# A change to a kernel

A Trainium2 kernel in raw Bass. Each change is traced through the code before it is run; then its result is given, and at the end why.

## The inputs

From the reference program:

~~~python
D_MODEL = 1024
BATCH = 1
SEQ = 256
DEPTH = 1
N_MIXERS = 2
N_ATTN_LAYERS = (DEPTH + N_MIXERS - 1) // N_MIXERS
N_FOURIER_LAYERS = DEPTH // N_MIXERS
N_DIFF_HEADS = 8
DIFF_HEAD_DIM = D_MODEL // N_DIFF_HEADS // 2
DIFF_V_DIM = 2 * DIFF_HEAD_DIM
Q_BLOCK = 128
N_FOURIER_GROUPS = 4
FOURIER_GROUP_DIM = D_MODEL // N_FOURIER_GROUPS
N_EXPERT_GROUPS = 4
EXPERTS_PER_GROUP = 4
N_EXPERTS = N_EXPERT_GROUPS * EXPERTS_PER_GROUP
EXPERT_TOP_K = 2
D_EXPERT = D_MODEL // 2
N_ADA = 6
ADA_INIT_SCALE = 0.5
EPS = 1e-6
N_ATTN_HEADS = 8
ATTN_HEAD_DIM = 64
KV_LATENT = 256
N_IDX_HEADS = 8
IDX_HEAD_DIM = 32
TOPK_MAX = 256
N_RWKV_HEADS = 8
RWKV_HEAD_DIM = 64
DECAY_LORA = 64
AAA_LORA = 64
GATE_LORA = 160
N_GROUPS = 4
EXPERTS_PER_GROUP_2 = 8
N_EXPERTS_2 = N_GROUPS * EXPERTS_PER_GROUP_2
D_EXPERT_2 = 512
TOP_K_EXPERTS = 2
NORM_EPS = 1e-6
GN_EPS = 64e-5
ATTN_W = N_ATTN_HEADS * ATTN_HEAD_DIM
RWKV_W = N_RWKV_HEADS * RWKV_HEAD_DIM
IDX_Q_W = N_IDX_HEADS * IDX_HEAD_DIM
def setup_inputs(seed=0):
    out = dict(first_inputs(seed))
    for name, value in second_inputs(seed + 1).items():
        if name != "x":
            out[name + "_2"] = value
    return out
def setup_inputs(seed=0):
    import zlib
    import numpy as np
    out = dict(_drawn_inputs(seed))
    spreads = {}
    factors = {'norm_mix': 6.666,
     'norm_ffn': 4.158,
     'attn_lam_q1': 3.155,
     'attn_lam_k1': 102.712,
     'attn_lam_q2': 6.639,
     'attn_lam_k2': 8.0,
     'attn_subln': 4.716,
     'router_group_b': 8.0,
     'router_expert_b': 7.964,
     'mix_norm_g_2': 4.313,
     'kv_norm_g_2': 28.621,
     'q_norm_g_2': 30.375,
     'k_norm_g_2': 32.938,
     'rwkv_w2_2': 5.41,
     'rwkv_a0_2': 7.459,
     'rwkv_k_k_2': 200.0,
     'rwkv_k_a_2': 8.0,
     'rwkv_ln_w_2': 200.0,
     'rwkv_ln_b_2': 197.439,
     'moe_norm_g_2': 14.388,
     'router_expert_bias_2': 32.474,
     'rwkv_w0_2': 2.686}
    for name, (base, spread) in spreads.items():
        noise = np.random.default_rng([zlib.crc32(name.encode()), seed]).standard_normal(out[name].shape)
        drawn = base * np.exp(spread * noise) if base else spread * noise
        out[name] = __import__('jax').numpy.asarray(drawn.astype(out[name].dtype))
    for name, factor in factors.items():
        out[name] = (out[name] * factor).astype(out[name].dtype)
    return out
~~~

## The kernel

This version passes the check below. Parts that the changes do not touch are left out, as marked.

~~~python
import math
from contextlib import ExitStack
import numpy as np
import concourse.bass as bass
from concourse import mybir
F32 = mybir.dt.float32
I32 = mybir.dt.int32
ALU = mybir.AluOpType
ACT = mybir.ActivationFunctionType
X = mybir.AxisListType.X
P = 128
S = 256
# ... lines 13 to 32 left out
def build(nc, inp, out, debug=None, until=99):
    ctx = ExitStack()
    with ctx:
# ... lines 36 to 38 left out
        def sem(name):
            if name not in sems:
                sems[name] = nc.alloc_semaphore(name)
            return sems[name]
# ... lines 43 to 71 left out
        before = sb("before", P)
# ... lines 73 to 94 left out
        def cell(i, kc=8, w=512):
            return ring[:, i * CELL:i * CELL + kc * w].rearrange("p (c n) -> p c n", c=kc)
        def w_cols(ap, a, b):
            return ap[:, a:b].rearrange("(c p) n -> p c n", p=P)
# ... lines 99 to 112 left out
        def load_perm(sp):
            vectors = (inp["norm_ffn"][0], inp["ada_b"][0, 3 * D:4 * D], inp["ada_b"][0, 4 * D:5 * D],
                       inp["moe_norm_g_2"][0], inp["ada_b_2"][0, 3 * D:4 * D], inp["ada_b_2"][0, 4 * D:5 * D])
# ... lines 116 to 136 left out
        def load_ada(sp, pieces_):
            for i in pieces_:
                if ada_earlier(i):
                    sp.wait_ge(sem(f"ada_used{ada_turn(i)}"), ada_earlier(i))
                if i < FIRST_ADA:
                    sp.dma_start(first_slot(i), inp["ada_w"][0][i * P:(i + 1) * P, 0:2 * D]).then_inc(sem(f"ada_loaded{i}"), 16)
                else:
                    sp.dma_start(side_slot(i), ada_source(inp["ada_w"][0], i // 4, i % 4)).then_inc(
# ... lines 145 to 166 left out
        def load_ada2(sp, k):
# ... lines 168 to 170 left out
            sp.dma_start(ada2_at(k), inp["ada_w_2"][0][k * P:(k + 1) * P, 2 * D:6 * D]).then_inc(sem(f"ada2_loaded{k % 2}"), 16)
# ... lines 172 to 191 left out
        def load_gate_bias(sp, dst):
            for i, m in enumerate((2, 5)):
                sp.dma_start(dst[:, i * D:(i + 1) * D], inp["ada_b_2"][0:1, m * D:(m + 1) * D]).then_inc(sem("g2_bias"), 16)
# ... lines 195 to 247 left out
            if apart:
                root(0)
                square(1)
            else:
                square(1)
                root(0)
            root(1)
        def rms_vector(v, n, t, out3, weight=None, name="xn_ready", perm=False):
            v.wait_ge(sem("ssq"), NT * n + t + 1)
            v.tensor_scalar(small[:, 10 + t:11 + t], small[:, 8 + t:9 + t], 1.0 / D, EPS, ALU.mult, ALU.add).then_inc(
                sem("ms_done"), 1)
            v.wait_ge(sem("root"), NT * n + t + 1)
            v_step(v.reciprocal(small[:, 14 + t:15 + t], small[:, 12 + t:13 + t]))
            if perm:
                ins = v.tensor_scalar(out3[:, t, :].rearrange("p (c q) -> p c q", c=KC),
                                      x3[:, t, :].rearrange("p (q c) -> p c q", c=KC),
                                      small[:, 14 + t:15 + t], None, ALU.mult)
            elif weight is None:
                ins = v.tensor_scalar(out3[:, t, :], x3[:, t, :], small[:, 14 + t:15 + t], None, ALU.mult)
            else:
                ins = v.scalar_tensor_tensor(out3[:, t, :], x3[:, t, :], small[:, 14 + t:15 + t], weight,
                                             ALU.mult, ALU.mult)
            ins.then_inc(sem(name), 1)
        def hT_tensor(pe, n, t):
            pe.wait_ge(sem("xn_ready"), NT * n + t + 1)
            for c in range(KC):
                o = (c % 2) * S + t * P
                last = pe.transpose(ps[4 + c // 2][:, o:o + P], xn3[:, t, c * P:(c + 1) * P], ident[:, :])
                if c % 2 and t == NT - 1:
                    last.then_inc(sem("hT_psum"), 1)
        def hT_args(n, c):
            m = 2 * (n % 2) * KC
            o = (c % 2) * S
            return hT[:, c, :], ps[4 + c // 2][:, o:o + S], modc[:, m + c:m + c + 1], modc[:, m + KC + c:m + KC + c + 1]
        HT_VECTOR, HT_SCALAR = (0, 1, 4, 5), (2, 3, 6, 7)
        def hT_vector(v, n):
            v.wait_ge(sem("modc_ready"), n + 1)
            for c in HT_VECTOR:
                v.wait_ge(sem("hT_psum"), 4 * n + c // 2 + 1)
                dst, src, scale, shift = hT_args(n, c)
                v.tensor_scalar(dst, src, scale, shift, ALU.mult, ALU.add).then_inc(sem("hT_done_v"), 1)
        def hT_scalar(act, n):
            act.wait_ge(sem("modc_ready"), (1, 2, 3, 4)[n])
            for c in HT_SCALAR:
                act.wait_ge(sem("hT_psum"), 4 * n + c // 2 + 1)
                dst, src, scale, shift = hT_args(n, c)
                act.activation(dst, src, ACT.Identity, scale=scale, bias=shift).then_inc(sem("hT_done_a"), 1)
        def hT_wait(eng, n, c=KC - 1):
            eng.wait_ge(sem("hT_done_v"), 4 * n + len([x for x in HT_VECTOR if x <= c]))
            a = len([x for x in HT_SCALAR if x <= c])
            if 4 * n + a:
                eng.wait_ge(sem("hT_done_a"), 4 * n + a)
        def router_width(ne):
            return 32 if 4 + ne <= 32 else 64
        def router_w(ne):
            w = router_width(ne)
            return tmp[:, 2048:2048 + KC * w].rearrange("p (c n) -> p c n", c=KC)
        part_logits = tmp[:, 3072:3072 + S]
        def router_pick(pool, ne):
            w = router_width(ne)
            p_step(pool.tensor_copy(unused[:, 0:4 + ne], ident[:, 0:4 + ne]))
            for j in range(1, P // w):
                ins = pool.tensor_tensor(unused[:, 0:4 + ne], unused[:, 0:4 + ne], ident[:, j * w:j * w + 4 + ne], ALU.add)
                if j < P // w - 1:
                    p_step(ins)
            ins.then_inc(sem("router_pick"), 1)
        def router_tensor(pe, k, ne):
            w, rw = router_width(ne), router_w(ne)
            tiles = P // w
            pe.wait_ge(sem(f"router{k}"), 64 if k == 0 else 48)
            for c in range(KC):
                hT_wait(pe, 2 * k + 1, c)
                j = c % tiles
                last = pe.matmul(ps[0][j * w:(j + 1) * w, 0:S], rw[:, c, :], hT[:, c, :], start=(c < tiles), stop=(c >= KC - tiles))
            last.then_inc(sem("part_psum"), 1)
            pe.wait_ge(sem("router_pick"), k + 1)
            pe.wait_ge(sem("part_out"), k + 1)
            for t in range(NT):
                last = pe.matmul(ps[t][:, 0:4 + ne], part_logits[:, t * P:(t + 1) * P], unused[:, 0:4 + ne], start=True, stop=True)
            last.then_inc(sem("logits"), 1)
# ... lines 328 to 333 stand in the diff
                    sem(f"m1_loaded{i}"), 16)
        MOE = [[inp["expert_w_gate"][0], inp["expert_w_up"][0], inp["expert_w_down"][0]],
               [inp["expert_w_gate_2"][0], inp["expert_w_up_2"][0], inp["expert_w_down_2"][0]]]
        def expert_cell(i):
            return cell(i) if i % 3 < 2 else cell(i, 4, 1024)
        def load_expert(sp, k, cells):
            for i in cells:
                sp.dma_start(ring[:, i * CELL:(i + 1) * CELL], MOE[k][i % 3][i // 3:i // 3 + 1, :, :].rearrange(
                    "o (p c) n -> p (o c n)", p=P)).then_inc(
                    sem(f"moe{k}_loaded{i}"), 16)
        rows_0 = acc[:, 0:512]
        N_ROWS_B = len(ROWS_B) + 6
        def start_sync(sp):
            for i, name in enumerate(("c", "c_2")):
                sp.dma_start(rowsC[8 * i:8 * i + 8, :], inp[name].rearrange("a (r n) -> (a r) n", n=P)).then_inc(
                    sem("c_loaded"), 16)
            load_ada(sp, range(1))
            sp.dma_start(x3, inp["x"][0].rearrange("(t p) d -> p t d", p=P)).then_inc(sem("x_loaded"), 16)
            load_ada(sp, range(1, 4))
            sp.wait_ge(sem("rows_zero"), 1)
            for name, n in ROWS_A:
# ... lines 355 to 361 stand in the diff
                sp.dma_start(rowsB[stB[name]:stB[name] + n, :], src.rearrange("(r n) -> r n", n=P)).then_inc(
                    sem("rowsB_loaded"), 16)
            for i, name in enumerate(("q_norm_g_2", "k_norm_g_2")):
                for h in range(2):
                    sp.dma_start(rowsB[nB + i:nB + i + 1, h * 64:(h + 1) * 64], inp[name]).then_inc(
                        sem("rowsB_loaded"), 16)
            mu = inp["rwkv_mu_2"].rearrange("a n -> (a n)")
            sp.dma_start(rowsB[MU0:MU0 + 14, :], mu[0:14 * P].rearrange("(r n) -> r n", n=P)).then_inc(
# ... lines 370 to 376 stand in the diff
            load_perm(sp)
        def start_pool(pool):
            p_step(pool.memset(ident[:, :], 0.0))
            pool.affine_select(out=ident[:, :], in_=ident[:, :], compare_op=ALU.not_equal, fill=1.0, base=0,
                               pattern=[[-1, P]], channel_multiplier=1).then_inc(sem("ident"), 1)
            pool.memset(rowsB, 0.0)
            pool.memset(rowsA, 0.0).then_inc(sem("rows_zero"), 1)
            pool.wait_ge(sem("rows_zero"), 1)
            p_step(pool.memset(ones[:, :], 1.0))
            p_step(pool.memset(headones[:, :], 1.0))
            p_step(pool.affine_select(out=before[:, :], in_=ones[:, :], compare_op=ALU.is_gt, fill=0.0, base=0,
                                      pattern=[[1, P]], channel_multiplier=-1))
            p_step(pool.memset(headones[0:64, 64:128], 0.0))
            p_step(pool.memset(headones[64:128, 0:64], 0.0))
            pool.iota(slot_ids[:, :], pattern=[[1, SLOTS]], base=0, channel_multiplier=0,
                      allow_small_or_imprecise_dtypes=True).then_inc(sem("const"), 1)
        def start_tensor(pe):
            pe.wait_ge(sem("ident"), 1)
            pe.wait_ge(sem("c_loaded"), 32)
            pe.transpose(ps[2][:, 0:16], rowsC, ident[0:16, 0:16]).then_inc(sem("c_psum"), 1)
            pe.wait_ge(sem("cond"), 1)
            for k in range(2):
                sum_first(pe, k)
            hT_tensor(pe, 0, 0)
            hT_tensor(pe, 0, 1)
            for k in range(2, 6):
                sum_first(pe, k)
            pe.wait_ge(sem("rowsA_loaded"), 16 * len(ROWS_A))
            pe.transpose(ps[0][:, 0:P], rowsA, ident[:, :]).then_inc(sem("colsA_psum"), 1)
            for k in range(6, 8):
                sum_first(pe, k)
            pe.wait_ge(sem("rows_0"), 1)
            for c in range(4):
                last = pe.transpose(ps[3][:, c * P:(c + 1) * P], rows_0[:, c * P:(c + 1) * P], ident[:, :])
            last.then_inc(sem("modc_psum"), 1)
        def start_scalar(act):
            act.wait_ge(sem("c_psum"), 1)
            act.activation(cond[:, :], ps[2][:, 0:16], ACT.Sigmoid).then_inc(sem("sig_c"), 1)
            rms_scalar(act, 0, xn_sb, ("x_loaded", 16, 16))
            act.wait_ge(sem("ada_used7"), 1)
            act.activation(rows_0, ps[1][:, :], ACT.Copy).then_inc(sem("rows_0"), 1)
        def start_vector(v):
            v.wait_ge(sem("sig_c"), 1)
            v.tensor_tensor(cond[:, :], cond[:, :], ps[2][:, 0:16], ALU.mult).then_inc(sem("cond"), 1)
            rms_vector(v, 0, 0, xn3)
            rms_vector(v, 0, 1, xn3)
            v.wait_ge(sem("colsA_psum"), 1)
            v_step(v.tensor_copy(colsA[:, 0:nA], ps[0][:, 0:nA]))
        H = 8
        U = H * NT
        qkT = tmp[:, :].rearrange("p (w h s) -> p w h s", w=2, h=H)
        v3 = xn3
        sub08 = qk_cols[:, 0:1]
        LAM_INIT = 0.8 - 0.6 * math.exp(0.0)
        sS = acc[:, 0:1536].rearrange("p (b n) -> p b n", b=3)
        aT = acc[:, 1536:2048].rearrange("p (b n) -> p b n", b=2)
        o_heads = side[:, 6144:8192]
        o3 = o_heads.rearrange("p (t d) -> p t d", t=NT)
        dist = (pos_t[:, 0:S], mask_t[:, 0:S])
        st_a = gate_t[:, 0:256]
        ADA_STEPS = (0, 2, 2, 0, 3, 3, 3, 2, 1)
        ada_at = [8 + sum(ADA_STEPS[:h]) for h in range(H + 2)]
        def fill_modc(v, count, vec_scale, vec_shift, ps_shift, ps_scale, norm_col, ada_shift, ada_scale):
            def shaped(a):
                return a.rearrange("p (j c) -> p j c", j=2) if len(ps_shift.shape) == 3 else a
            shift, scale = modc[:, vec_shift:vec_shift + KC], modc[:, vec_scale:vec_scale + KC]
            v_step(v.tensor_tensor(shaped(shift), ps_shift, shaped(ada_shift), ALU.add))
            v_step(v.tensor_tensor(shaped(scale), ps_scale, shaped(ada_scale), ALU.add))
            v.scalar_tensor_tensor(scale, scale, 1.0, norm_col, ALU.add, ALU.mult).then_inc(sem("modc_ready"), 1)
            v.wait_ge(sem("modc_ready"), count)
        def per_head(at, hs):
            return st_a[:, at:at + U].rearrange("p (t h) -> p t h", t=NT)[:, :, hs]
        def head_root(act, n, hs):
            act.wait_ge(sem("o_ms"), n + 1)
            act.activation(per_head(208, hs), per_head(224, hs), ACT.Sqrt).then_inc(sem("o_root"), 1)
        def norm_heads(v, n, hs):
            v.wait_ge(sem("o_sq"), U if n else U - 2)
            v.tensor_scalar(per_head(224, hs), per_head(128, hs), 1.0 / P, EPS, ALU.mult, ALU.add).then_inc(sem("o_ms"), 1)
            v.wait_ge(sem("o_root"), n + 1)
            v_step(v.reciprocal(per_head(240, hs), per_head(208, hs)))
            og = o_heads.rearrange("p (t h d) -> p t h d", t=NT, d=P)
            for t in range(NT):
                o_, r_ = og[:, t, hs, :], per_head(240, hs)[:, t, :]
                ins = v.tensor_tensor(o_, o_, r_.unsqueeze(2).broadcast_to((P, o_.shape[1], P)), ALU.mult)
            ins.then_inc(sem("o_normed"), 1)
        def gate_add(v, i, bank0):
            v.wait_ge(sem("gb_loaded"), 32)
            v.wait_ge(sem("g_psum"), i + 1)
            for n in range(2):
                a = g_b[:, i, n * 512:(n + 1) * 512]
                ins = v.tensor_tensor(a, ps[bank0 + n][:, :], a, ALU.add)
            ins.then_inc(sem("g_out"), 1)
        if True:
            def attention_sync(sp):
                load_ada(sp, range(8, 12))
                for i in (4, 5):
                    sp.wait_ge(sem(f"ada_used{i}"), 1)
                load_attn(sp, (1,))
                for i in (6, 7):
                    sp.wait_ge(sem(f"ada_used{i}"), 1)
                load_attn(sp, (3, 5))
                for i, m in enumerate((2, 5)):
                    sp.dma_start(g_b[:, i, :], inp["ada_b"][0:1, m * D:(m + 1) * D].broadcast_to((P, D))).then_inc(
                        sem("gb_loaded"), 16)
                load_ada(sp, range(12, 24))
                sp.wait_ge(sem("v_psum"), H // 2)
                sp.dma_start(cell(4), w_cols(inp["attn_w_out"][0], 0, 512)).then_inc(sem("wo1_loaded0"), 16)
                load_expert(sp, 0, (0, 2))
                sp.wait_ge(sem("v_psum"), H)
                sp.dma_start(cell(5), w_cols(inp["attn_w_out"][0], 512, 1024)).then_inc(sem("wo1_loaded1"), 16)
                load_expert(sp, 0, (1, 3))
            def attention_pool(pool):
                for t in range(NT):
                    last = pool.iota(dist[t], pattern=[[-1, S]], base=t * P, channel_multiplier=1,
                                     allow_small_or_imprecise_dtypes=True)
                    last.then_inc(sem("dist"), 1)
# ... lines 493 to 500 stand in the diff
                        last = pe.matmul(ps[6][:, w * S:(w + 1) * S], cell(2 * w + h // 4)[:, c, (h % 4) * P:(h % 4 + 1) * P],
                                         hT[:, c, :], start=(c == 0), stop=(c == KC - 1))
                    if half and w:
# ... lines 504 to 511 stand in the diff
                        last = pe.matmul(ps[7][:, t * P:(t + 1) * P], hT[:, c, t * P:(t + 1) * P],
                                         cell(4 + h // 4)[:, c, (h % 4) * P:(h % 4 + 1) * P],
                                         start=(c == 0), stop=(c == KC - 1))
                    if t:
                        last.then_inc(sem("v_psum"), 1)
                def scores(u):
                    h, t = u // NT, u % NT
                    if t == 0:
                        pe.wait_ge(sem("qk_out"), h + 1)
                    if u >= 2:
                        pe.wait_ge(sem("att_biased"), u - 1)
                    for w in range(2):
                        last = pe.matmul(ps[2 * (u % 2) + w][:, 0:S], qkT[w * 64:(w + 1) * 64, 0, h, t * P:(t + 1) * P],
                                         qkT[w * 64:(w + 1) * 64, 1, h, :], start=True, stop=True)
                    last.then_inc(sem("att_scores"), 1)
                def turn(u):
                    pe.wait_ge(sem("att_a"), u + 1)
                    if u:
                        pe.wait_ge(sem("att_aT"), u)
                    for k in range(2):
                        last = pe.transpose(ps[4][:, k * P:(k + 1) * P], sS[:, u % 3, k * P:(k + 1) * P], ident[:, :])
                    last.then_inc(sem("att_aT_psum"), 1)
                def av(u):
                    h = u // NT
                    pe.wait_ge(sem("att_aT"), u + 1)
                    pe.wait_ge(sem("v_out"), h + 1)
                    if u:
                        pe.wait_ge(sem("att_o"), u)
                    for k in range(2):
                        last = pe.matmul(ps[5][:, 0:P], aT[:, u % 2, k * P:(k + 1) * P],
                                         v3[:, k, h * P:(h + 1) * P], start=(k == 0), stop=(k == 1))
                    last.then_inc(sem("att_av"), 1)
                hT_wait(pe, 0)
                def rows_b():
                    pe.wait_ge(sem("rowsB_loaded"), 16 * N_ROWS_B)
                    pe.transpose(ps[5][:, 0:P], rowsB, ident[:, :]).then_inc(sem("colsB_psum"), 1)
                for h in range(H):
                    a, b = 2 * h - 2, 2 * h - 1
                    if h < H:
                        project_qk(h, 0, 0)
                    if h:
                        scores(a)
                    if h < H:
                        project_qk(h, 0, 1)
                    if h:
                        scores(b)
                    project_qk(h, 1, 0)
                    project_qk(h, 1, 1)
                    if h:
                        turn(a)
                    project_v(h, 0)
                    if h:
                        turn(b)
                        if h == 1:
                            pe.wait_ge(sem("colsB_done"), 1)
                        av(a)
                    project_v(h, 1)
                    if h:
                        av(b)
                    else:
                        rows_b()
                scores(U - 2)
                scores(U - 1)
                vec_ready(pe, 2)
                pe.wait_ge(sem("qk_out"), H)
                pe.wait_ge(sem("v_out"), H)
                ada_rows(pe, 2, 6, "g_psum")
                vec_ready(pe, 4)
                pe.wait_ge(sem("att_biased"), U - 1)
                ada_columns(pe, (3,), ps[1][:, 0:KC], "modc_psum", perm=True)
                turn(U - 2)
                ada_columns(pe, (4,), ps[1][:, KC:2 * KC], "modc_psum", perm=True)
                turn(U - 1)
                av(U - 2)
                av(U - 1)
            def attention_scalar(act):
                hT_scalar(act, 0)
                def exponentials(u):
                    act.wait_ge(sem("att_max"), u + 1)
                    for w in range(2):
# ... lines 592 to 732 left out
        def output_sync(sp):
            load_router(sp, 0, inp["router_group_w"][0], inp["router_expert_w"][0].rearrange("d g e -> d (g e)"),
                        inp["router_group_b"], inp["router_expert_b"].rearrange("a g e -> a (g e)"))
# ... lines 736 to 742 left out
        def output_tensor(pe):
# ... lines 744 to 758 left out
            for g in range(4):
# ... lines 760 to 764 left out
                for i, c in enumerate(OT_ORDER):
# ... lines 766 to 768 left out
                    last = pe.matmul(ps[g][:, :], oT[:, c, t * P:(t + 1) * P], cell(4 + n)[:, c, :],
# ... lines 770 to 813 left out
        def load_group(sp, quad, g, experts=(0, 4)):
            j, half = g % 6 // 2, g % 2
# ... lines 816 to 818 left out
            o = half * 2048
# ... lines 820 to 958 left out
        def experts_quads(afterwards):
# ... lines 960 to 994 left out
            def quads_tensor(pe):
                def gather(half):
                    for c in range(4 * half, 4 * half + 4):
                        for t in range(NT):
                            last = pe.matmul((gate_ps, up_ps)[half][:, (c % 4) * P:(c % 4 + 1) * P],
# ... lines 1000 to 1004 left out
                def project(i, g0, bank, gathered=None):
                    for half in range(2):
                        if gathered is not None:
                            pe.wait_ge(sem("q_gat_done"), gathered + half + 1)
                        group_ready(i, g0 + half)
                        w = group(g0 + half).rearrange("p (e c n) -> p e c n", e=4, c=4)
                        for c in range(4 * half, 4 * half + 4):
# ... lines 1012 to 1089 left out
            def quads_scalar(act):
                def take(half, count):
                    act.wait_ge(sem("q_gat_psum"), count)
                    for c in range(4 * half, 4 * half + 4):
                        last = act.activation(xg[:, c, :], (gate_ps, up_ps)[half][:, (c % 4) * P:(c % 4 + 1) * P],
# ... lines 1095 to 1241 left out
        def experts(k, ne, sides, afterwards):
# ... lines 1243 to 1310 left out
            def pairs_tensor(pe):
                def gather(half):
                    for c in range(4 * half, 4 * half + 4):
                        for t in range(NT):
                            last = pe.matmul((gate_ps, up_ps)[half][:, (c % 4) * P:(c % 4 + 1) * P],
# ... lines 1316 to 1392 left out
            def pairs_scalar(act):
                def take(half, count):
                    act.wait_ge(sem("gat_psum" + n), count)
                    for c in range(4 * half, 4 * half + 4):
                        last = act.activation(xg[:, c, :], (gate_ps, up_ps)[half][:, (c % 4) * P:(c % 4 + 1) * P],
# ... lines 1398 to 1454 left out
        def ada2_side(eng, it):
            ws, a = acc[:, 2 * D:4 * D], acc[:, 0:2 * D]
            if eng is nc.sync:
                if not isinstance(it, int) or it:
                    eng.wait_ge(sem("ada2_row_used"), it)
                eng.dma_start(ws, inp["ada_w_2"][0][bass.ds(it * P, P), 0:2 * D]).then_inc(sem("ada2_row_loaded"), 16)
# ... lines 1461 to 1464 left out
        def after_first(sp, last_pair):
            sp.dma_start(g_b[:, 0, :], inp["norm_final"].rearrange("(a n) -> a n", a=1).broadcast_to((P, D))).then_inc(
# ... lines 1467 to 1526 left out
        w_in = inp["w_in_2"][0]
# ... lines 1528 to 1595 left out
        def p2(i, kc=8, w=512):
            return cell(i % MIX_CELLS, kc, w)
# ... lines 1598 to 1615 left out
        kv_up = cell(5)[:, 0:4, :].rearrange("p (c m) n -> p c (m n)", c=2)
# ... lines 1617 to 1620 left out
        if True:
            def project_sync(sp):
                for i in range(2):
                    p2_load(sp, i, p2(i), w_cols(w_in, *pieces[i]))
                for r in range(4):
                    sp.dma_start(krep[:, :, r * 32:(r + 1) * 32], w_cols(w_in, 1024, 1056)).then_inc(sem("ki_loaded"), 16)
                sp.dma_start(wi_w, w_cols(w_in, 1056, 1064)).then_inc(sem("ki_loaded"), 16)
                sp.dma_start(kv_up, inp["w_kv_up_2"][0].rearrange("(c p) n -> p c n", p=P)).then_inc(sem("kv_up_loaded"), 16)
                p2_load(sp, 2, p2(2), w_cols(w_in, *pieces[2]))
                load_ada2(sp, 2)
                load_ada2(sp, 3)
                p2_load(sp, 3, p2(3), w_cols(w_in, *pieces[3]))
                load_ada2(sp, 4)
                sp.wait_ge(sem("pj_psum"), at("pj_q", 2))
                p2_load(sp, 4, p2(4), w_cols(w_in, *pieces[4]))
# ... lines 1636 to 1638 left out
                p2_load(sp, 5, p2(5)[:, :, 0:288], w_cols(w_in, *pieces[5]))
                sp.wait_ge(sem("pj_shift"), 4)
                sp.wait_ge(sem("lora_zero"), 1)
                p2_load(sp, LORA, lora[0:64, 0:512], inp["rwkv_w2_2"][0])
                p2_load(sp, LORA, lora[64:128, 0:512], inp["rwkv_a2_2"][0])
                p2_load(sp, LORA, lora[:, 512:1024], inp["rwkv_g2_2"][0][0:128, :])
                p2_load(sp, LORA, lora[0:32, 1024:1536], inp["rwkv_g2_2"][0][128:160, :])
# ... lines 1646 to 1788 left out
        def load_gates(sp, i):
            p2_load(sp, GATE0 + i, p2(GATE0 + i), w_cols(w_in, GA0 + i * 512, GA0 + (i + 1) * 512))
        gates_sb = p2(GATE0).rearrange("p (k t) (w n) -> p w k t n", t=NT, w=4)
        if True:
# ... lines 1793 to 1929 left out
            def sparse_vector(v):
# ... lines 1931 to 1949 left out
                for r in range(TOPK // 8):
# ... lines 1951 to 1956 left out
                    for x in BESIDE.get(r, ()):
                        if x == "k":
                            head_norm(v, sq6, 48, "k_act", "k", side[:, 0:1024])
                        elif isinstance(x, int):
# ... lines 1961 to 2168 left out
        branch_w = [cell(i, 4, 1024) for i in range(2)]
        QA, QTA, QB, QTB, PTA, PTB, OTM, UH = range(8)
        if True:
# ... lines 2172 to 2177 left out
            def recur_sync(sp):
                sp.wait_ge(sem("prep_act"), at("gate_out", 1))
                load_gates(sp, 3)
                for i, name in enumerate(("w_branch_attn_2", "w_branch_rwkv_2")):
                    sp.wait_ge(sem("side_gate"), 2 + 8 * (i + 1))
                    sp.dma_start(branch_w[i], inp[name][0].rearrange("(c p) n -> p c n", p=P)).then_inc(
# ... lines 2184 to 2379 left out
        out_w = [cell(2), side[:, CELL:2 * CELL].rearrange("p (c n) -> p c n", c=KC)]
        if True:
            def scan_sync(sp):
                sp.wait_ge(sem("side_gate"), 26)
                sp.dma_start(out_w[0], w_cols(inp["w_out_2"][0], 0, 512)).then_inc(sem("out_loaded0"), 16)
# ... lines 2385 to 2566 left out
        if True:
            def merge_sync(sp):
                sp.wait_ge(sem("attn_branch"), 8)
                sp.dma_start(out_w[1], w_cols(inp["w_out_2"][0], 512, 1024)).then_inc(sem("out_loaded1"), 16)
                load_router(sp, 1, inp["router_group_w_2"][0], inp["router_expert_w_2"][0], None, inp["router_expert_bias_2"])
# ... lines 2572 to 2578 left out
            def merge_tensor(pe):
                pe.wait_ge(sem("branch_loaded1"), 16)
                for m in range(8):
                    if m >= 4:
                        pe.wait_ge(sem("branch_out"), m - 3)
                    elif m == 1:
# ... lines 2585 to 2696 left out
def kernel(**inputs):
# ... lines 2698 to 2700 left out
    arrays, inp = {}, {}
    for name, value in inputs.items():
# ... lines 2703 to 2706 left out
        inp[name] = nc.dram_tensor("in_" + name, a.shape, mybir.dt.from_np(a.dtype), kind="ExternalInput").ap()
    out = nc.dram_tensor("out_x", OUT_SHAPE, F32, kind="ExternalOutput").ap()
    build(nc, inp, out)
    r = run_bass_kernel_spmd(nc, [arrays], core_ids=[0])
    return r.results[0]["out_x"]
~~~

## The check

Each version is built for the chip and then run in the instruction-level simulator with its race detector on. The run must end, and the outputs must be finite and agree with the reference within bounds. A version can fail by a data race, a semaphore race, a deadlock, NaN or inf, wrong values, a read of memory that it has not written, or a refusal by the build. The simulator fills memory that was never written with NaN and refuses most reads of bytes that still belong to an earlier tile.

## Change 1, to the kernel above

~~~diff
--- before.py
+++ after.py
@@ -328,6 +328,16 @@
         def router_scalar(act, k):
             act.wait_ge(sem("part_psum"), k + 1)
             act.activation(part_logits, ps[0][:, 0:S], ACT.Copy).then_inc(sem("part_out"), 1)
+        def load_attn_half(sp, cells, half):
+            for i in cells:
+                o = half * 256
+                sp.dma_start(cell(i)[:, :, o:o + 256], w_cols(inp["attn_w_in"][0], i * 512 + o, i * 512 + o + 256)).then_inc(
+                    sem(f"m1_loaded{i}"), 16)
+        def attn_ready(pe, i, h):
+            if i % 2 == 0 and h % 4 in (0, 2):
+                pe.wait_ge(sem(f"m1_loaded{i}"), 16 + 8 * (h % 4))
+            elif h % 4 == 0:
+                pe.wait_ge(sem(f"m1_loaded{i}"), 16)
         def load_attn(sp, cells):
             for i in cells:
                 sp.dma_start(cell(i), w_cols(inp["attn_w_in"][0], i * 512, (i + 1) * 512)).then_inc(
@@ -355,7 +365,7 @@
                 sp.dma_start(rowsA[stA[name]:stA[name] + n, :], inp[name].rearrange("a n -> (a n)").rearrange("(r n) -> r n", n=P)).then_inc(
                     sem("rowsA_loaded"), 16)
             load_ada(sp, range(4, 8))
-            load_attn(sp, (0, 2))
+            load_attn_half(sp, (0, 2, 4), 0)
             for name, n in ROWS_B:
                 src = inp[name]
                 src = src.rearrange("a h d -> (a h d)") if name == "rwkv_r_k_2" else src.rearrange("a n -> (a n)")
@@ -370,7 +380,7 @@
                 sem("rowsB_loaded"), 16)
             sp.dma_start(rowsB[MU0 + 14:MU0 + 15, 0:32], mu[14 * P:14 * P + 32].rearrange("(a n) -> a n", a=1)).then_inc(
                 sem("rowsB_loaded"), 16)
-            load_attn(sp, (4,))
+            load_attn_half(sp, (0, 2, 4), 1)
             for i, name in enumerate(("attn_lam_q1", "attn_lam_k1", "attn_lam_q2", "attn_lam_k2")):
                 sp.dma_start(lam_in[:, i, :], inp[name][0:1, :].broadcast_to((P, 64))).then_inc(
                     sem("lam_loaded"), 16)
@@ -493,8 +503,7 @@
             def attention_tensor(pe):
                 def project_qk(h, w, half):
                     if half == 0:
-                        if h % 4 == 0:
-                            pe.wait_ge(sem(f"m1_loaded{2 * w + h // 4}"), 16)
+                        attn_ready(pe, 2 * w + h // 4, h)
                         if h and w == 0:
                             pe.wait_ge(sem("qk_out"), h)
                     for c in range(4 * half, 4 * half + 4):
@@ -504,8 +513,7 @@
                         last.then_inc(sem("qk_psum"), 1)
                 def project_v(h, t):
                     if t == 0:
-                        if h % 4 == 0:
-                            pe.wait_ge(sem(f"m1_loaded{4 + h // 4}"), 16)
+                        attn_ready(pe, 4 + h // 4, h)
                         if h:
                             pe.wait_ge(sem("v_out"), h)
                     for c in range(KC):
~~~

### Trace

1. Hunks in order.
 - Hunk 1 adds `load_attn_half` (256 columns of each cell, +16 on `m1_loaded{i}`) and `attn_ready` (PE waits of 16 or 32).
 - Hunk 2, in `start_sync`: `load_attn(sp, (0, 2))` becomes `load_attn_half(sp, (0, 2, 4), 0)`, so cell 4 is touched earlier.
 - Hunk 3: `load_attn(sp, (4,))` becomes `load_attn_half(sp, (0, 2, 4), 1)`.
 - Hunk 4, `project_qk`: the wait at h % 4 == 0 becomes `attn_ready(pe, 2 * w + h // 4, h)`.
 - Hunk 5, `project_v`: the same with index `4 + h // 4`.

2. Shapes and addresses. `cell(i)` is [128, 8, 512] in fp32. The half is `cell(i)[:, :, o:o + 256]`, with o = 0 or 256. The source is `w_cols(inp["attn_w_in"][0], i * 512 + o, i * 512 + o + 256)`, which gives [128, 8, 256]. For i = 4 and half 1 the source columns are 2304 to 2560 and the destination columns 256 to 512. The shapes match. Dim 0 is the partitions, the later steps stay inside a row, and each run is 1024 bytes. The DMAs are issued from SP with no cast. Both operands are legal, and the two halves tile the 512 columns exactly.

3. Which half does each head read? `project_qk` reads columns `(h % 4) * P:(h % 4 + 1) * P` of `cell(2 * w + h // 4)`.
 - h = 0 and 1 read columns 0 to 255, which is half 0.
 - h = 2 and 3 read columns 256 to 511, which is half 1.
 - `project_v` uses the same columns of `cell(4 + h // 4)`.
 The intended split agrees with the reads.

4. Wait values.
 - h = 0: i is 0, 2 (w = 1) and 4 (v). All are even and h % 4 = 0, so the wait is 16 + 0 = 16.
 - h = 1: neither branch applies, and PE order carries the earlier wait.
 - h = 2: i is 0, 2 and 4, and the wait is 16 + 8 * 2 = 32.
 - h = 3: nothing.
 - h = 4: i is 1, 3 and 5, all odd, so the `elif` waits 16. Those cells come through the unchanged `load_attn`, one DMA each, total 16.
 - h = 6: i is odd, so the first branch fails, and h % 4 = 2 fails the second. No wait is needed, because the full cell came at h = 4.
 - h = 7: nothing.
 Each even semaphore totals 32, so no wait exceeds its total, and no deadlock arises from these counts.

5. Does writing cell 4 earlier overwrite something live? The previous version loaded cells 0 and 2, then the rowsB pieces, then cell 4. No `wait_ge` stands between hunks 2 and 3: the lines there are the `ROWS_B` loop, the q/k norm rows and the two `mu` pieces, all plain `dma_start`. Moving cell 4 ahead therefore drops no wait. The slots held by ada pieces 4 to 7 are guarded by `ada_used4` to `ada_used7` before cells 1, 3 and 5. The definitions of `first_slot` and `side_slot` are left out, but the set of SP waits that precede cell 4 is unchanged.

6. Is later reuse of the cells still safe? `sp.wait_ge(sem("v_psum"), H // 2)` precedes the reload of cell 4 and `load_expert(sp, 0, (0, 2))`. `v_psum` reaches 4 at the end of h = 3. By then PE has passed the waits for 32 on cells 0, 2 and 4 at h = 2, so both halves have landed and been read. That reuse is ordered.

7. Can the wait for 16 be met by something other than half 0? Two DMAs add to `m1_loaded0`:
 - D0: `load_attn_half(sp, (0, 2, 4), 0)`, +16.
 - D1: `load_attn_half(sp, (0, 2, 4), 1)`, +16.
 SP issues D1 after D0 and the rowsB loads, and nothing on SP waits for D0 to land or for PE to pass its wait for 16. Both can be in flight.

 The Trainium skill's page on DMA bandwidth and descriptors says that up to 16 SDMA engines finish independently and each adds 1. It also says that with two DMAs in flight on one semaphore, a wait for the first count can pass on the second's early completions while the first still has data outstanding. It says that completion is not FIFO per issuing engine.

 In numbers: 15 engines finish D0 and one is slow. Some engine finishes D1 as well, and the semaphore reads 15 + 1 = 16. `pe.wait_ge(sem("m1_loaded0"), 16)` passes, and the h = 0 matmul reads `cell(0)[:, c, 0:128]` with eight partitions not landed.

8. Does another PE wait close this gap? Before h = 0, PE waits on `hT_wait(pe, 0)`. That depends on `modc_ready` and `hT_psum`, hence on the ada pieces, x and rowsA. None of these carries any fact about D0 or D1. `rowsB_loaded`, waited for in `rows_b()`, comes after the first projections. In practice the weights may be long in place by then, but that is timing and not an order. The same gap exists for `m1_loaded2` (w = 1, half 0) and `m1_loaded4` (`project_v(0, 0)`).

9. Do the intermediate waits differ in kind from those already printed? `c_loaded` is waited for at 32 of 32, `gb_loaded` at 32 of 32, `rowsA_loaded` at `16 * len(ROWS_A)` and `rowsB_loaded` at `16 * N_ROWS_B`, each the full total. Before this change `m1_loaded{i}` had one DMA per semaphore. The waits for 16 of 32 here are intermediate values on a shared semaphore. The waits for 32 at h = 2 are sound.

10. PSUM and the other engines: the banks of `project_qk` (6) and `project_v` (7), the `qk_out` and `v_out` waits and the start/stop flags are untouched. Nothing is found there.

11. Weighing. Addresses, columns, totals and reuse all hold, so wrong values, deadlock and refusal are unlikely. The fault is that the wait for 16 on `m1_loaded0`, then on 2 and 4, can be met by increments of either half. It holds by structure whatever the timing, and a stale read of the cell would only follow from it. The forecast is that the race detector reports a semaphore race at the first such wait. The remaining doubt is whether the detector treats two DMAs of one SP queue as ordered.

Verdict before the run: it fails with a semaphore race (chance of passing: 10 in 100).

### Result

The version failed with a semaphore race.

~~~text
SemaphoreRace: PE (I-460) waits for semaphore $112 m1_loaded0 >= 16, which can be met by SP (I-69) (incremented it to 16) and also by SP (I-88) (incremented it to 32): on hardware the wait may pass after either.
~~~

## Trying a fix

Step 7 found this: PE (I-460) waits for `m1_loaded0` >= 16 while SP (I-69) and SP (I-88) both increment it. The second halves need their own count: one shared semaphore awaited at its full 48 spends fewest semaphores and also mends `m1_loaded2` and `m1_loaded4`.

~~~diff
--- before.py
+++ after.py
@@ -333,10 +333,10 @@
                 o = half * 256
                 sp.dma_start(cell(i)[:, :, o:o + 256], w_cols(inp["attn_w_in"][0], i * 512 + o, i * 512 + o + 256)).then_inc(
-                    sem(f"m1_loaded{i}"), 16)
+                    sem("m1_second" if half else f"m1_loaded{i}"), 16)
         def attn_ready(pe, i, h):
-            if i % 2 == 0 and h % 4 in (0, 2):
-                pe.wait_ge(sem(f"m1_loaded{i}"), 16 + 8 * (h % 4))
-            elif h % 4 == 0:
+            if h % 4 == 0:
                 pe.wait_ge(sem(f"m1_loaded{i}"), 16)
+            elif i % 2 == 0 and h % 4 == 2:
+                pe.wait_ge(sem("m1_second"), 48)
         def load_attn(sp, cells):
             for i in cells:
~~~

Each `m1_loaded{i}` again has one DMA and a wait for its full 16. `m1_second` gets three increments of 16, and its only wait value is 48, so no subset can meet it. PE passes it at h = 2, before `v_psum` reaches 4 and the cells are reloaded. The remaining risks are the one extra semaphore against the limit and a left-out wait on `m1_loaded` for 32; neither looks likely. Chance of passing: 91 in 100.

The patched version passed the check.

The pass confirms that the separate count removes the reported race in the simulator; the patched version was not run on a chip. It cures the fault but orders more than needed: at h = 2 the first `project_qk` waits for the second halves of cells 0, 2 and 4, though it reads cell 0 only. Three semaphores with waits of 16 would order each read only after the load that it needs. No other printed place needs mending.

## Why change 1 failed

For a wait for at least a count, an increment that the wait did not count is safe when it is ordered after the wait, or after the increments that were counted; the second half's increment was ordered after neither. That its DMA is issued later does not help, since the Trainium skill's page on DMA bandwidth and descriptors states that completion is not FIFO per issuing engine. Before the change each `m1_loaded{i}` had one DMA.

A chip could be harmed: the page reports stale partitions observed on trn2 from such sharing. How often it would happen here was not run.

The trace in hindsight. The forecast was right, and by the right cause. Step 7 decided it, step 8 found no earlier PE wait that covers these loads, and step 9 noted the waits below a semaphore's total. Step 5 rested partly on the left-out `first_slot` and `side_slot`, and said so; the pass of the patched version, which keeps the early load of cell 4, supports that step in the simulator only. The result settles the doubt in step 11 for these increments: that both DMAs are issued from SP, one after the other, does not order the second's completion after the first's. The gap that steps 8 and 11 named for the semaphores of cells 2 and 4 is not in the message; the patched version removes it there too.

To carry over. When one load is split into several DMAs, check every wait for less than the semaphore's total: unless the later DMA is issued only after that wait has passed, or after the DMAs that it counts have completed, give the part waited for its own semaphore, or make the wait for the total.
